# A change to a kernel

A Trainium2 kernel in Tile. Each change is traced through the code before it is run; then its result is given, and at the end why.

## The inputs

From the reference program:

~~~python
D_MODEL = 1024
BATCH = 1
SEQ = 256
DEPTH = 2
N_MIXERS = 2
HEAD_DIM = 64
N_HEADS = D_MODEL // HEAD_DIM
N_RWKV = (DEPTH + 1) // 2
N_MOBA = DEPTH // 2
DECAY_LORA = max(32, int(round(1.8 * D_MODEL ** 0.5 / 32)) * 32)
AAA_LORA = max(32, int(round(1.8 * D_MODEL ** 0.5 / 32)) * 32)
GATE_LORA = max(32, int(round(0.6 * D_MODEL ** 0.8 / 32)) * 32)
GN_EPS = HEAD_DIM * 1e-5
MOBA_BLOCK = 256
MOBA_TOPK = 3
Q_CHUNK = 128
ROPE_THETA = 10000.0
D_FF = -(-8 * D_MODEL // (3 * 256)) * 256
ALPHA = (2 * DEPTH) ** 0.25
BETA = (8 * DEPTH) ** -0.25
LN_EPS = 1e-5
kernel_name = 'rwkv7_moba_deepnorm_hybrid'
_drawn_inputs = setup_inputs
def setup_inputs(seed: int = 0) -> dict:
    key = jax.random.key(seed)
    ks = iter(jax.random.split(key, 32))
    C, H, N, F = D_MODEL, N_HEADS, HEAD_DIM, D_FF
    nrm = lambda shape, s: jax.random.normal(next(ks), shape, jnp.float32) * s
    return {
        'x': nrm((BATCH, SEQ, C), 1.0),
        'rwkv_mu': jax.random.uniform(next(ks), (N_RWKV, 6, C), jnp.float32),
        'rwkv_w_rkv': nrm((N_RWKV, 3, C, C), C ** -0.5),
        'rwkv_w0': jax.random.uniform(next(ks), (N_RWKV, C), jnp.float32, -5.0, 0.5),
        'rwkv_w1': nrm((N_RWKV, C, DECAY_LORA), C ** -0.5),
        'rwkv_w2': nrm((N_RWKV, DECAY_LORA, C), 0.5 * DECAY_LORA ** -0.5),
        'rwkv_a0': nrm((N_RWKV, C), 0.1),
        'rwkv_a1': nrm((N_RWKV, C, AAA_LORA), C ** -0.5),
        'rwkv_a2': nrm((N_RWKV, AAA_LORA, C), 0.5 * AAA_LORA ** -0.5),
        'rwkv_g1': nrm((N_RWKV, C, GATE_LORA), C ** -0.5),
        'rwkv_g2': nrm((N_RWKV, GATE_LORA, C), GATE_LORA ** -0.5),
        'rwkv_k_k': 0.85 + nrm((N_RWKV, C), 0.05),
        'rwkv_k_a': 1.0 + nrm((N_RWKV, C), 0.05),
        'rwkv_r_k': nrm((N_RWKV, H, N), 0.1),
        'rwkv_gn_g': 1.0 + nrm((N_RWKV, C), 0.05),
        'rwkv_gn_b': nrm((N_RWKV, C), 0.02),
        'rwkv_w_o': nrm((N_RWKV, C, C), BETA * C ** -0.5),
        'moba_w_qkv': nrm((N_MOBA, C, 3 * C), C ** -0.5),
        'moba_w_o': nrm((N_MOBA, C, C), BETA * C ** -0.5),
        'ffn_w_in': nrm((DEPTH, C, 2 * F), C ** -0.5),
        'ffn_w_down': nrm((DEPTH, F, C), BETA * F ** -0.5),
        'ln_mix_g': 1.0 + nrm((DEPTH, C), 0.05),
        'ln_mix_b': nrm((DEPTH, C), 0.02),
        'ln_ffn_g': 1.0 + nrm((DEPTH, C), 0.05),
        'ln_ffn_b': nrm((DEPTH, C), 0.02),
    }
def setup_inputs(seed=0):
    import zlib
    import numpy as np
    out = dict(_drawn_inputs(seed))
    spreads = {}
    factors = {'rwkv_w1': 8.0,
     'rwkv_w2': 8.0,
     'rwkv_a0': 6.288,
     'rwkv_k_k': 8.0,
     'rwkv_k_a': 5.326,
     'rwkv_gn_g': 6.049,
     'rwkv_gn_b': 8.0}
    for name, (base, spread) in spreads.items():
        noise = np.random.default_rng([zlib.crc32(name.encode()), seed]).standard_normal(out[name].shape)
        drawn = base * np.exp(spread * noise) if base else spread * noise
        out[name] = __import__('jax').numpy.asarray(drawn.astype(out[name].dtype))
    for name, factor in factors.items():
        out[name] = (out[name] * factor).astype(out[name].dtype)
    return out
~~~

## The kernel

This version passes the check below. Parts that the changes do not touch are left out, as marked.

~~~python
import math
from contextlib import ExitStack
import concourse.bass as bass
import concourse.tile as tile
from concourse import mybir
from concourse._compat import with_exitstack
F32 = mybir.dt.float32
F32R = mybir.dt.float32r
AF = mybir.ActivationFunctionType
ALU = mybir.AluOpType
AX = mybir.AxisListType
PSUM = bass.MemoryType.PSUM
D = 1024
T = 256
H = 16
HD = 64
KT = D // 128
FF = 2816
NJ = FF // 128
C = 64
NC = T // C
ALPHA = 4.0 ** 0.25
LN_EPS = 1e-5
GN_EPS = HD * 1e-5
DEC = math.exp(-0.5)
SCALE = HD ** -0.5
HALF = (slice(0, 64), slice(64, 128))
TOK = (slice(0, 128), slice(128, 256))
NSLOT = 25
RAW, SPL = 3, 4
FIRST = 2
TAIL = 4
AHEAD = 0.2
INFLIGHT = 3
TICK, WARM = 10.24 / 3, 3060
MARGIN = 0.9
FILLS = (2, 2, 2, 2, 1, 1, 1, 1)
FILLI = (0, 0, 0, 0)
FREE = 8
LAG = 2
KPS = 4
W2AT = 1
SELAT = 5
SPLITR = True
LATE = 0.93
FENCE = True
GQ = -1
GW = "T"
HELD = 0
RING = True
CUTS = (tuple(slice(*x) for x in ((0, 512), (512, 1024))), tuple(slice(*x) for x in ((0, 512), (512, 1024))),
        tuple(slice(*x) for x in ((512, 1024), (0, 512))))
OFF = ('ka', 'kb1', 'xxv')
MIXR = 'dve'
MIXA = "dve"
BON = 'pool'
BONW = 'g'
ORDERED = False
PL = {'wo0': [0, 1, 2, 3, 4, 5, 6, 7, 8, 9, 10, 11], 'qkv': [0, 1, 2, 3, 4, 5, 6, 7], 'wo1': [4, 5, 6, 7], 'v': [0, 1, 2, 3, 4, 5, 6, 7], 'in1': [2, 3]}
LD = {}
MIXV = 'dve'
MIXG = 'pool'
def LEADS(specs):
    res, n = {}, {}
    for i, x in enumerate(specs):
        k = n[x[0]] = n.get(x[0], -1) + 1
        if x[0] in LD:
            a, b, c = LD[x[0]]
            if a <= k < b:
                res[i] = c
    return res
def POOLED(specs):
    res, n = set(), {}
    for i, x in enumerate(specs):
        k = n[x[0]] = n.get(x[0], -1) + 1
        if k in PL.get(x[0], ()):
            res.add(i)
    return res
MU, W0, A0, KK, KA, RK, GNG, GNB = 0, 48, 56, 64, 72, 80, 88, 96
ORDER = mybir.DependencyInfo(mybir.DependencyClass.NoSync, mybir.DependencyReason.DATA)
class Stream:
    def __init__(self, engines, wp, slot, specs, I, gates):
        self.sync, self.act, self.dve, self.pool = engines
        self.pooled, self.hold = POOLED(specs), {}
        self.lead = LEADS(specs)
        self.wp, self.slot, self.specs, self.I, self.gates = wp, slot, specs, I, gates
        self.nl = self.nu = 0
        self.raw, self.sp, self.freed, self.done, self.ring = {}, {}, {}, {}, []
        self.split = [Event() for _ in specs]
        self.used = [Event() for _ in range(len(specs) + 1)]
    def load(self, upto):
        while self.nl < len(self.specs) and (self.nl < upto or self.specs[self.nl][1] == "native"):
# ... lines 93 to 96 left out
            else:
                raw = self.wp.tile([128, 1024], F32, tag="raw", name=f"raw{i}", bufs=RAW)
# ... lines 99 to 106 left out
    def run(self):
        for i, (name, kind, a, b, rows, src) in enumerate(self.specs):
# ... lines 109 to 115 left out
            if kind in ("native", "raw"):
                self.sp[i] = r
                self.I.reach(self.split[i], r)
                continue
            hl = []
            for t in ("hi", "lo")[:1 if kind in ("stack", "cast") else 2]:
                if kind in ("keep", "cast"):
                    x = self.slot([1024], f"{t}{i}", F32R)
                else:
                    x = self.wp.tile([128, 1024], F32R, tag=t, name=f"{t}{i}", bufs=SPL)
# ... lines 126 to 133 left out
            if kind in ("stack", "cast"):
                (self.pool.tensor_copy if kind == "cast" else self.act.copy)(out=hl[0], in_=r)
                yield hl[0]
                x = slice(rows // 3 * 2, rows)
                if kind == "stack":
                    (self.pool if i in self.pooled else self.dve).tensor_tensor(hl[0][x], r[x], hl[0][x].bitcast(F32), ALU.subtract)
                self.freed[i] = self.I.clk.ready(hl[0])
                self.sp[i] = hl
                self.I.reach(self.split[i], hl[0])
                continue
            n = 2 if name == "wo0" else 1
            c = b // n
            for j in range(n):
                self.act.copy(out=hl[0][:, :, j * c:(j + 1) * c], in_=r[:, :, j * c:(j + 1) * c])
                yield hl[0][:, :, j * c:(j + 1) * c]
                (self.pool if i in self.pooled else self.dve).tensor_tensor(hl[1][:, :, j * c:(j + 1) * c], r[:, :, j * c:(j + 1) * c],
                                       hl[0][:, :, j * c:(j + 1) * c].bitcast(F32), ALU.subtract)
            self.freed[i] = self.I.clk.ready(hl[1])
            self.sp[i] = hl
            self.I.reach(self.split[i], hl[1])
    def get(self, name):
        n = self.nu
        assert self.specs[n][0] == name, (self.specs[n][0], name)
        self.nu += 1
        self.I.reach(self.used[n])
        self.done[n - 1] = self.I.clk.free.get("PE", 0.0)
        self.freed.setdefault(n - 1, self.done[n - 1])
        yield self.split[n]
        return self.sp.pop(n)
TABLES = {AF.Sigmoid: ("sigmoid",), AF.Tanh: ("sigmoid", "exp", "silu"), AF.Exp: ("exp",), AF.Sqrt: ("sqrt",),
          AF.Silu: ("silu",)}
class Clock:
    def __init__(self):
        self.free, self.written, self.floor = {"DMA": 0.0, "ACT": 0.6, "POOL": 0.6}, {}, 0.0
        self.queue = 0.584
        self.table, self.ordered = None, ORDERED
        self.columns = {}
    @staticmethod
    def region(x):
        pitch, n = x.ap[0]
        p0, lo = divmod(x.offset, pitch)
        dims = sorted(((st, m) for st, m in x.ap[1:] if m > 1), reverse=True)
        span = [1 + sum((m - 1) * st for st, m in dims[i:]) for i in range(2)]
        period = dims[0][0] if dims and span[1] < dims[0][0] else 0
        return x.name, (p0, p0 + n, lo, lo + span[0], period, lo % period if period else 0, span[1])
    @staticmethod
    def meets(a, b):
        if a[0] >= b[1] or b[0] >= a[1] or a[2] >= b[3] or b[2] >= a[3]:
            return False
        if a[4] and a[4] == b[4]:
            d = (b[5] - a[5]) % a[4]
            return d < a[6] or a[4] - d < b[6]
        return True
    def ready(self, *aps):
        t = 0.0
        for x in aps:
            name, r = self.region(x)
            t = max([t] + [w for q, w in self.written.get(name, ()) if self.meets(q, r)])
        return t
    def write(self, x, t):
        name, r = self.region(x)
        old = [q for q in self.written.get(name, ()) if not (r[0] <= q[0][0] and q[0][1] <= r[1] and r[2] <= q[0][2]
                                                             and q[0][3] <= r[3] and not r[4])]
        self.written[name] = [q for q in old if q[0] != r] + [(r, t)]
    def low(self, t):
        tick = int(t / TICK)
        return self.columns.get(tick, 0.0) < MARGIN * WARM * (t / TICK - tick)
# ... lines 201 to 248 left out
class Engine:
    def __init__(self, tc, eng, name, clk):
        self.tc, self.eng, self.name, self.clk, self.last, self.held = tc, eng, name, clk, None, None
    def __getattr__(self, op):
        f = getattr(self.eng, op)
        def call(*args, **kw):
            ins = f(*args, **kw).ins
            self.clk.charge(self.name, op, args, kw)
            if op != "dma_start":
                held = self.last if self.clk.ordered else self.held
                if held is not None:
                    self.tc.add_manual_dep(ins, held.name, ORDER, reason="order of issue")
                self.last = ins
        return call
    def fence(self):
        if FENCE:
            self.held = self.last
class Event:
    def __init__(self):
        self.t = None
class Issue:
    def __init__(self, clk):
        self.clk, self.now, self.parts, self.n = clk, 0.0, [], 0
    def add(self, rank, gen, thin=False):
        self.parts.append([rank, self.n, 0.0, gen, self.clk.floor, thin])
        self.n += 1
    def reach(self, ev, *aps):
        ev.t = max(self.now, self.clk.ready(*aps))
    def idle(self, eng):
        return lambda: self.clk.free.get(eng, 0.0) - AHEAD
    def after(self, aps, fn, *args, rank=0):
        def part():
            yield aps
            fn(*args)
        self.add(rank, part())
    def when(self, y):
        if isinstance(y, Event):
            return y.t
        if callable(y):
            return y()
        if isinstance(y, (int, float)):
            return y
        return self.clk.ready(*(y if isinstance(y, (tuple, list)) else (y,)))
# ... lines 292 to 304 left out
def weight_specs(a):
    specs = []
    def s1(name, key, idx, kind="split", cols=128):
        specs.append((name, kind, KT, cols, 128, a[key][idx]))
    def s2(name, key, cb, kind="split"):
        for q in range(4):
            specs.append((name, kind, 2, 512, 128, a[key][cb * 4 + q]))
    def ffn(i):
        for n in range(2 * FIRST):
            specs.append((f"in{i}", "split", 4, 256, 128, a[f"w_if{i}"][n]))
        for j in range(FIRST, NJ):
            for u in range(2):
                s1(f"in{i}", f"w_in{i}", (j - FIRST) * 2 + u)
            if LAG <= j < NJ - TAIL + LAG:
                specs.append((f"down{i}", "split", 1, 1024, 128, a[f"w_dn{i}"][j - LAG]))
        for j in range(NJ - TAIL, NJ):
            specs.append((f"down{i}", "keep", 1, 1024, 128, a[f"w_dn{i}"][j]))
    for p in range(KT):
# ... lines 323 to 348 left out
def trunk(ctx, tc, a, out):
# ... lines 350 to 352 left out
    pe, sync = Engine(tc, nc.tensor, "PE", clk), Engine(tc, nc.sync, "SP", clk)
    const = ctx.enter_context(tc.tile_pool(name="const", bufs=1))
    wp = ctx.enter_context(tc.tile_pool(name="wp", bufs=2))
    sm = ctx.enter_context(tc.tile_pool(name="sm", bufs=2))
    tp = ctx.enter_context(tc.tile_pool(name="tp", bufs=NSLOT))
    pp = ctx.enter_context(tc.tile_pool(name="pp", bufs=8, space=PSUM))
    l0 = ctx.enter_context(ExitStack())
    early = ctx.enter_context(ExitStack())
    ep = early.enter_context(tc.tile_pool(name="ep", bufs=8))
    uid = [0]
    def nm(s):
        uid[0] += 1
        return f"{s}{uid[0]}"
    def bank(name):
        return pp.tile([128, 512], F32, tag="ps", name=nm(name))
    def slot(shape, name, dtype=F32):
        return tp.tile([128] + shape, dtype, tag="t4", name=nm(name))
    def early_slot(shape, name, dtype=F32):
        return ep.tile([128] + shape, dtype, tag="e4", name=nm(name))
    def half_slot(name, dtype=F32):
        return sm.tile([128, 2, T], dtype, tag="w2", name=nm(name), bufs=6)
    I = Issue(clk)
    E = {}
    def ev(name):
        return E.setdefault(name, Event())
    W = Stream((sync, act, dve, pool), wp, slot, weight_specs(a), I, {"wo0": ev(GW), **({"qkv": ev(f"hs0{NJ - 1 - GQ}")} if GQ >= 0 else {})})
    for i in range(2):
        at = [n for n, x in enumerate(W.specs) if x[0] == f"in{i}"][0]
        nxt = [n for n in range(at + 2 * FIRST, len(W.specs)) if W.specs[n][1] == "split"]
        for n in range(2 * FIRST):
            W.hold[nxt[n]] = ev(f"held{i}{n}")
    def mm(ps, lhsT, rhs, start, stop, **kw):
        pe.matmul(ps, lhsT, rhs, start=start, stop=stop, **kw)
    def tr(ps, src):
        pe.transpose(ps, src, ident)
    def table(fn, after):
        t = sm.tile([128, 1], F32, tag="tbl", name=nm("tbl"))
        act.activation(t, after, fn, bias=eps_ln, scale=0.0)
    eps_ln = const.tile([128, 1], F32, name="eps_ln")
    pool.memset(eps_ln, LN_EPS)
    eps_gn = const.tile([128, 1], F32, name="eps_gn")
    pool.memset(eps_gn, GN_EPS)
    table(AF.Sigmoid, eps_ln)
    vec = const.tile([128, 104], F32, name="vec")
# ... lines 397 to 408 left out
    cst = const.tile([128, 514], F32, name="cst")
# ... lines 410 to 413 left out
    ommu = const.tile([128, 48], F32, name="ommu")
    dve.tensor_scalar(ommu, vec[:, 0:48], -1.0, 1.0, ALU.mult, ALU.add)
    omka = const.tile([128, 8], F32, name="omka")
    dve.tensor_scalar(omka, vec[:, KA:KA + 8], -1.0, 1.0, ALU.mult, ALU.add)
    selrk = const.tile([128, KT, 2], F32, name="selrk")
    def pieces(new=slot):
        return [(new([4, T], "xhi", F32R), new([4, T], "xlo", F32R)) for _ in range(2)]
    def split(hi, lo, src, done=None, eng=dve):
        yield src
        act.copy(out=hi, in_=src)
        yield hi
        eng.tensor_tensor(lo, src, hi.bitcast(F32), ALU.subtract)
        if done is not None:
            done()
    def count(n, fn):
        left = [n]
        def call():
            left[0] -= 1
            if left[0] == 0:
                fn()
        return call
    def c4(x):
        return x.rearrange("p a (c t) -> p a c t", c=NC)
    def on(name):
        return pool if name in OFF else dve
    def a2(ps):
        return ps.rearrange("p (a t) -> p a t", a=2)
    def mm_s1(ps, w, xs, name=None):
        n = 0
        for k in range(KT):
            if name is not None and k % 2 == 0:
                yield ev(f"{name}{k // 2}")
            xh, xl = xs[k // 4]
            for ww, xx in ((w[0], xh), (w[1], xh), (w[0], xl)):
                mm(ps, ww[:, k, :], xx[:, k % 4, :], start=(n == 0), stop=(n == 3 * KT - 1))
                n += 1
            if k % 4 == 3:
                yield 0.0
    def mm_s2(ps, w, xs, k0, half, first, last):
        n = 0
        for kk in range(2):
            xh, xl = xs[(k0 + kk) // 4]
            k = (k0 + kk) % 4
            for ww, xx in ((w[0], xh), (w[1], xh), (w[0], xl)):
                mm(ps, xx[:, k, TOK[half]], ww[:, kk, :], start=(first and n == 0), stop=(last and n == 5))
                n += 1
    def load_gb(g_, b_):
        res = []
        for src in (g_, b_):
            t = slot([D], "gb")
            act.dma_start(t, bass.AP(tensor=src.tensor, offset=src.offset, ap=[[0, 128], [1, D]]))
            res.append(t)
        return res
    def turn(src, q, name):
        ps = bank(name)
        for k in range(4):
            tr(ps[:, k * 128:(k + 1) * 128], src[:, (q * 4 + k) * 128:(q * 4 + k + 1) * 128])
        return ps.rearrange("p (k t) -> p k t", k=4)
    def layer_norm(hps, x, gb, cuts, done):
        g, b = gb
        st = sm.tile([128, 3, 6], F32, tag="lnst", name=nm("lnst"))
# ... lines 475 to 479 left out
        mv = sm.tile([128, 2], F32, tag="lnmv", name=nm("lnmv"))
        dve.bn_aggr(mv, st[:, :len(cuts), :])
        rs = sm.tile([128, 1], F32, tag="lnrs", name=nm("lnrs"))
# ... lines 483 to 487 left out
        for cb in range(2):
            sl = slice(cb * 512, cb * 512 + 512)
            if cb == 1:
                dve.scalar_tensor_tensor(x[:, sl], x[:, sl], mv[:, 0:1], g[:, sl], ALU.subtract, ALU.mult)
# ... lines 492 to 494 left out
    def norm_and_turn(ev_in, hps, x, gb, xs, half, done, cuts):
        yield ev_in
        fin = count(2, lambda: I.reach(done, xs[0][1][:, :, TOK[half]], xs[1][1][:, :, TOK[half]]))
        def turned(q):
            def part():
                yield x[:, q * 512:(q + 1) * 512]
                v = turn(x, q, "tr")
                I.add(1, split(xs[q][0][:, :, TOK[half]], xs[q][1][:, :, TOK[half]], v, done=fin))
            I.add(1, part())
        yield from layer_norm(hps, x, gb, cuts, turned)
    mixed = {}
    xx = [slot([4, T], "xx") for _ in range(2)]
    def shifts():
        for u in range(4):
            q, o = u // 2, (u % 2) * 2
            yield xT[q][:, o:o + 2, :]
            pool.tensor_tensor(xx[q][:, o:o + 2, :], xT[q][:, o:o + 2, 0:T], xT[q][:, o:o + 2, 1:T + 1], ALU.subtract)
    raws = {}
    def mix(rank, name, n, new=None, first=False, eng=dve):
        xs = mixed[name] = pieces(new) if new is not None else [slot([4, T], "mix") for _ in range(2)]
        left = count(4, lambda: I.reach(ev(name), *(p for x in xs for p in (x if new is not None else (x,)))))
        def fin(u):
            I.reach(ev(f"{name}{u}"), *(x[:, (u % 2) * 2:(u % 2) * 2 + 2, :] for x in (xs[u // 2] if new is not None else xs[u // 2:u // 2 + 1])))
            left()
# ... lines 519 to 548 left out
        for u in range(4):
            I.add(rank, part(u))
    av, Ev = [slot([4, T], "a") for _ in range(2)], [slot([4, T], "E") for _ in range(2)]
    G, Gi = [slot([4, NC, C + 1], "G") for _ in range(2)], Ev
    GC = const.tile([128, KT, NC], F32, name="GC")
    def lora():
# ... lines 555 to 562 left out
        for k in range(KT):
            mm(ps, w1a1[:, k, :], xT[k // 4][:, k % 4, 1:T + 1], start=(k == 0), stop=False)
        yield mw
        for k in range(KT):
            mm(ps, mw[:, k, :], xx[k // 4][:, k % 4, :], start=False, stop=(k == KT - 1))
        I.add(1, gate(0, ps))
        I.add(1, gate(1, ps))
    def gate(n, ps):
        hr = sm.tile([128, T], F32R, tag="lr", name=nm("lr"))
        yield ps
        if n == 0:
            src = sm.tile([128, T], F32, tag="lf", name=nm("lf"), bufs=1)
            for h in HALF:
                act.activation(src[h], ps[:64], AF.Tanh)
            yield src
            act.copy(out=hr, in_=src)
        else:
            src = ps
            for h in HALF:
                act.copy(out=hr[h], in_=ps[64:])
        yield hr
        dve.tensor_tensor(hr[64:], src[64:], hr[64:].bitcast(F32), ALU.subtract)
        lst, col, done = ((Ev, W0, "w"), (av, A0, "a"))[n]
        def sigmoid(u, ps):
            for j in range(2):
                p = u * 2 + j
                act.activation(lst[p // 4][:, p % 4, :], ps[:, j * T:(j + 1) * T], AF.Sigmoid,
                               bias=vec[:, col + p:col + p + 1], scale=1.0)
            if u % 2 == 1:
                I.reach(ev(f"{done}{u // 2}"), lst[u // 2])
# ... lines 593 to 595 left out
        for u in range(4):
            zp = bank("z")
            for j in range(2):
                p = u * 2 + j
                zj, cols = zp[:, j * T:(j + 1) * T], slice(p * 128, (p + 1) * 128)
                mm(zj, hi[:, cols], hr, True, False)
                mm(zj, lo[:64, cols], hr[:64], False, True)
            I.after(zp, sigmoid, u, zp)
            yield 0.0
    def decays(g):
# ... lines 606 to 619 left out
    AR = [slot([2, NC, 2, C], "AR") for _ in range(4)]
    nsq, ksrc = [], {}
    def norms(u):
# ... lines 623 to 632 left out
        for hf in range(2):
            for j in range(2):
                h = hf * 16 + (u * 2 + j) * 2
                mm(nsq[0][:, h:h + 2], sq[:, j, TOK[hf]], sel2, True, True)
        I.reach(ev(f"ss{u}"), nsq[0])
    rn = const.tile([128, 32], F32, name="rn")
    rnT = const.tile([48, T], F32R, name="rnT")
    def rnorms():
# ... lines 641 to 652 left out
        yield ps[:16, :T]
        act.copy(out=rnT[:16], in_=ps[:16, :T])
        yield rnT[:16]
        dve.tensor_tensor(rnT[32:], ps[:16, :T], rnT[:16].bitcast(F32), ALU.subtract)
        I.reach(ev("rn"), rnT)
    def weigh(u):
# ... lines 659 to 667 left out
        for j, x in enumerate(ksrc[u]):
            js = slice(0, 2) if len(ksrc[u]) == 1 else j
            dve.tensor_tensor(kg[g][:, o:o + 2, :][:, js], x, w[:, js], ALU.mult)
        I.reach(ev(f"ka{u}"), kg[g][:, o:o + 2, :])
        yield ev(f"G{g}")
        yield I.idle("DVE")
        for hp in range(2):
            r = HALF[hp]
            on(f"kb{hp}").tensor_tensor(KB[u][r, :, :, hp, :], c4(kg[g][r, o:o + 2, :]), c4(Gi[g][r, o:o + 2, :]), ALU.mult)
        yield I.idle("DVE")
        on("av").tensor_tensor(av[g][:, o:o + 2, :], av[g][:, o:o + 2, :], Gi[g][:, o:o + 2, :], ALU.mult)
        I.reach(ev(f"kd{u}"), KB[u], av[g][:, o:o + 2, :])
    SC = SCh = None
    BKt = [slot([2, 2, NC, C], "BKt") for _ in range(4)]
    KB = [slot([2, NC, 2, C], "KB") for _ in range(4)]
    sb = const.tile([128, 2, 16], F32, name="sb")
    rk = {}
    def keys(q):
# ... lines 686 to 688 left out
        for j in range(2):
            mm(rb[:, j * T:(j + 1) * T], lora2[2][0][:, q * 2 + j, :], rnT, True, True)
        kk = kkr[g][:, o:o + 2, :]
        yield rb
        dve.tensor_tensor(kk, kk, a2(rb), ALU.mult)
        yield ev(f"G{g}")
        for j in range(2):
            dve.scalar_tensor_tensor(AR[q][:, j, :, 0, :], kkr[g][:, o + j, :].rearrange("p (c t) -> p c t", c=NC),
                                     -1.0, G[g][:, o + j, :, 0:C], ALU.mult, ALU.mult)
        yield ev(f"kd{q}")
        for hp in range(2):
            r = HALF[hp]
            on(f"kk{hp}").tensor_tensor(KB[q][r, :, :, 1 - hp, :], c4(kkr[g][r, o:o + 2, :]), c4(av[g][r, o:o + 2, :]), ALU.mult)
        I.reach(ev(f"kb{q}"), KB[q], AR[q][:, :, :, 0, :])
    def receptance(q, ps):
        g, o = q // 2, (q % 2) * 2
        yield ps
        yield ev(f"G{g}")
        r = a2(ps)
        dve.tensor_tensor(AR[q][:, :, :, 1, :], c4(r), G[g][:, o:o + 2, :, 1:C + 1], ALU.mult)
        I.reach(ev(f"ar{q}"), AR[q][:, :, :, 1, :])
        yield ev(f"ka{q}")
        yield I.idle("DVE")
        rk[q] = half_slot("rk")
        dve.tensor_tensor(rk[q], r, kg[g][:, o:o + 2, :], ALU.mult)
        I.reach(ev(f"rk{q}"), rk[q])
    def scores(q):
        yield ev(f"kb{q}")
        yield ev(f"ar{q}")
        yield ev("SC")
        fin = count(4, lambda: I.reach(ev(f"sc{q}"), SC[:, :, q * 2:q * 2 + 2]))
        def done(j, hp, ps):
            dve.tensor_tensor(SC[:, hp, q * 2 + j], ps.rearrange("p (c t) -> p c t", c=NC),
                              mask[:, None, :].to_broadcast([128, NC, 128]), ALU.mult)
            fin()
        for j in range(2):
            for hp in range(2):
                rs = HALF[hp]
                ps = bank("sc")
                for c in range(NC):
                    mm(ps[:, c * 128:(c + 1) * 128], KB[q][rs, j, c].rearrange("p o t -> p (o t)"),
                       AR[q][rs, j, c].rearrange("p o t -> p (o t)"), True, True)
                I.after(ps, done, j, hp, ps)
                yield 0.0
    def transposed(q):
        yield ev(f"sc{q}")
        def done(j, ps):
            act.copy(out=BKt[q][:, j].rearrange("p a c t -> p c a t"), in_=ps.rearrange("p (c a t) -> p c a t", c=NC, a=2))
        for j in range(2):
            ps = bank("bkt")
            for c in range(NC):
                tr(ps[:, c * 128:(c + 1) * 128], KB[q][:, j, c].rearrange("p o t -> p (o t)"))
            I.after(ps, done, j, ps)
            yield 0.0
    def bonus_sums():
        ps = bank("bonus")
        for q in range(4):
            yield ev(f"rk{q}")
            for hf in range(2):
                for j in range(2):
                    p = q * 2 + j
                    mm(ps[:, hf * 16 + p * 2:hf * 16 + p * 2 + 2], rk[q][:, j, TOK[hf]], selrk[:, p, :], True, True)
        yield ps[:, :32]
        act.copy(out=sb, in_=ps[:, :32].rearrange("p (a h) -> p a h", a=2))
        I.reach(ev("sb"), sb)
    def blk(hp, d, d2):
        r = 64 * (1 - hp) + 32 * d
        return SCh[r:r + 32, hp, :, 32 * d2:32 * d2 + 32]
    def inverse():
        LT, TT, TN = slot([32, 32], "LT"), slot([32, 32], "TT"), slot([32, 32], "TN")
        tmp = sm.tile([128, 256], F32, tag="tmp", name="tmp", bufs=1)
# ... lines 760 to 784 left out
        for hp in range(2):
            I.add(4, merge(hp, TN, nps, tps), True)
        for hp in range(2):
            r = 64 * (1 - hp)
            dve.transpose(TN[r:r + 32].rearrange("t h s -> t s h"), TT[32 * hp:32 * hp + 32])
            I.reach(ev(f"TN{hp}"), TN[r:r + 32])
            yield I.idle("DVE")
        for d in (1, 0):
            for hp in range(2):
                q = 2 * d + hp
                dve.transpose(blk(hp, d, d).rearrange("s h t -> s t h"),
                              TT[32 * q:32 * q + 32].rearrange("p s t -> p t s"))
                I.reach(ev(f"back{d}{hp}"), blk(hp, d, d))
                yield I.idle("DVE")
    ready = count(4, lambda: I.reach(ev("T"), SC))
    def merge(hp, TN, nps, tps):
        r = 64 * (1 - hp)
        lo, hi = slice(r, r + 32), slice(r + 32, r + 64)
        parts = [(q, slice(q * 16, q * 16 + 16)) for q in range(2)]
        yield ev(f"TN{hp}")
        for q, hs in parts:
            for i in range(16):
                mm(nps[q][hi, i * 32:(i + 1) * 32], blk(hp, 0, 1)[:, q * 16 + i, :], TN[lo, q * 16 + i, :], True, True)
            I.after(nps[q][hi], lambda q, hs: act.copy(out=TN[hi, hs, :], in_=nps[q][hi].rearrange("p (h s) -> p h s", h=16)), q, hs)
        yield from fill(FILLI[hp])
        yield ev(f"back1{hp}")
        def done(q, hs):
            act.copy(out=blk(hp, 0, 1)[:, hs, :], in_=tps[q][lo].rearrange("p (h s) -> p h s", h=16))
            ready()
        for q, hs in parts:
            yield TN[hi, hs, :]
            for i in range(16):
                mm(tps[q][lo, i * 32:(i + 1) * 32], TN[hi, q * 16 + i, :], blk(hp, 1, 1)[:, q * 16 + i, :], True, True)
            I.after(tps[q][lo], done, q, hs)
        yield from fill(FILLI[2 + hp])
    vt = [slot([D], "v") for _ in range(2)]
    UV = [slot([2, KT, HD], "UV") for _ in range(NC)]
    yt = [slot([H, HD], "y") for _ in range(2)]
    filled = [0]
    def fill(n=1):
        for _ in range(n):
            k = filled[0]
            if k == 16 - FREE:
                return
            filled[0] += 1
            I.reach(ev(f"go{k}"))
            yield ev(f"fill{k}")
    def recurrence():
        S, zs, sp, fins = [None, None], [None, None], [None, None], {}
        group = [(f, i, f * 4 + i, slice(i * 64, (i + 1) * 64)) for f in range(2) for i in range(4)]
        def each(f):
            for i in range(4):
                for hp in range(2):
                    yield i, f * 4 + i, slice(i * 64, (i + 1) * 64), hp, HALF[hp], HALF[1 - hp]
        def z_done(f, z):
            zs[f] = sm.tile([128, 4, HD], F32, tag="zs", name=nm("zs"))
            act.copy(out=zs[f], in_=z[:, :256].rearrange("p (h d) -> p h d", h=4))
            I.reach(ev(f"zs{f}"), zs[f])
        def step_z(f, c):
            if c > 0:
                yield S[f]
            z = bank("z")
            for i, p, ds, hp, vr, ur in each(f):
                mm(z[ur, ds], SC[vr, hp, p, c, 0:64], UV[c][vr, hp, p, :], start=True, stop=(c == 0))
                if c > 0:
                    mm(z[ur, ds], AR[p // 2][vr, p % 2, c, 0, :], S[f][vr, i, :], start=False, stop=True)
            E[f"zs{f}"] = Event()
            I.after(z[:, :256], z_done, f, z)
        def u_done(f, c, u):
            for hp, cp in ((0, dve.tensor_copy), (1, act.copy)):
                ur = HALF[1 - hp]
                cp(out=UV[c][ur, hp, f * 4:f * 4 + 4, :], in_=u[ur, :256].rearrange("p (h d) -> p h d", h=4))
            I.reach(ev(f"u{f}"), UV[c][:, :, f * 4:f * 4 + 4, :])
        def step_u(f, c):
            yield ev(f"zs{f}")
            u = bank("u")
            for i, p, ds, hp, vr, ur in each(f):
                mm(u[ur, ds], SC[ur, hp, p, c, 0:64], zs[f][ur, i, :], True, True)
            E[f"u{f}"] = Event()
            I.after(u[:, :256], u_done, f, c, u)
        def s_done(f, c, s):
            Sn = sm.tile([128, 4, HD], F32, tag=f"S{f}", name=nm("S"))
            sv = s[:, :256].rearrange("p (a d) -> p a d", a=4)
            gc = GC[:, f * 4:f * 4 + 4, c:c + 1].to_broadcast([128, 4, HD])
            if c == 0:
                dve.tensor_tensor(Sn, sv, gc, ALU.mult)
            else:
                dve.tensor_tensor(Sn, sv, S[f], ALU.add)
                dve.tensor_tensor(Sn, Sn, gc, ALU.mult)
            S[f] = Sn
            I.reach(ev(f"S{f}"), Sn)
        def step_s(f, c):
            yield ev(f"u{f}")
            s = bank("s")
            for i, p, ds, hp, vr, ur in each(f):
                mm(s[vr, ds], BKt[p // 2][:, p % 2, hp, c, :], UV[c][:, hp, p, :], True, True)
            E[f"S{f}"] = Event()
            I.after(s[:, :256], s_done, f, c, s)
        def y_done(f, c, y):
            y3 = yt[c // 2].rearrange("p (h a) d -> p a h d", a=2)
            for hp in range(2):
                act.copy(out=y3[HALF[c % 2], hp, f * 4:f * 4 + 4], in_=y[HALF[hp], :256].rearrange("p (h d) -> p h d", h=4))
            fins[f, c // 2]()
        def step_y(f, c, Sc):
            yield ev(f"u{f}")
            if c % 2 == 0:
                fins[f, c // 2] = count(2, lambda: I.reach(ev(f"y{c // 2}{f}"), yt[c // 2]))
            y = bank("y")
            for i, p, ds, hp, vr, ur in each(f):
                if c > 0:
                    mm(y[vr, ds], AR[p // 2][vr, p % 2, c, 1, :], Sc[vr, i, :], start=True, stop=False)
                mm(y[vr, ds], SC[:, hp, p, c, 64:128], UV[c][:, hp, p, :], start=(c == 0), stop=True)
            I.after(y[:, :256], y_done, f, c, y, rank=1)
        yield ev("T")
        for hp in range(2):
            yield ev(f"back0{hp}")
        old = [None, None]
        for c in range(NC):
            for f in range(2):
                g, e = 1 - f, c - 1 + f
                if c > 0:
                    yield ev(f"S{f}")
                old_f = S[f]
                yield from fill((8 if c < 2 else 16) - FREE - filled[0])
                yield ev(f"v{f}{c // 2}")
                yield from step_z(f, c)
                if 0 <= e < NC - 1:
                    yield from step_s(g, e)
                yield from fill(FILLS[2 * c + f])
                yield from step_u(f, c)
                if e >= 0:
                    yield from step_y(g, e, old[g])
                old[f] = old_f
        yield from step_y(1, NC - 1, old[1])
    gT, Q = [slot([4, T], "gT") for _ in range(2)], [slot([4, T], "Q") for _ in range(2)]
    def bonus():
        yield ev("sb")
        yield ev(BONW)
        for hf in range(2):
            for f in range(2):
                yield ev(f"v{f}{hf}")
            v3 = vt[hf].rearrange("p (h d) -> p h d", h=H)
            for f in range(2):
                hs = slice(f * 8, f * 8 + 8)
                beng = dict(pool=pool, dve=dve)[BON]
                if BON == "dve":
                    yield I.idle("DVE")
                beng.tensor_tensor(v3[:, hs], v3[:, hs], sb[:, hf, hs, None].to_broadcast([128, 8, HD]), ALU.mult)
            yield ev("g")
            for q in range(2):
                yield vt[hf][:, q * 512:(q + 1) * 512]
                v = turn(vt[hf], q, "bo")
                yield v
                yield I.idle("DVE")
                for k in range(4):
                    i = GNB + q * 4 + k
                    dve.scalar_tensor_tensor(Q[q][:, k, TOK[hf]], v[:, k, :], vec[:, i:i + 1], gT[q][:, k, TOK[hf]],
                                             ALU.add, ALU.mult)
                yield Q[q][:, :, TOK[hf]]
                gs, i = gT[q][:, :, TOK[hf]], GNG + q * 4
                pool.tensor_tensor(gs, gs, vec[:, i:i + 4, None].to_broadcast([128, 4, 128]), ALU.mult)
                I.reach(ev(f"Q{hf}{q}"), Q[q][:, :, TOK[hf]], gs)
    xs0 = pieces()
    def group_norm(hf, f):
        st = sm.tile([128, 8, 6], F32, tag="gst", name=nm("gst"))
        mv = sm.tile([128, 8, 2], F32, tag="gmv", name=nm("gmv"))
        rs = sm.tile([128, 8], F32, tag="grs", name=nm("grs"))
        y = yt[hf][:, f * 8:f * 8 + 8, :]
        yield ev(f"y{hf}{f}")
        for h0 in range(0, 8, 4):
            yield I.idle("DVE")
            for h in range(h0, h0 + 4):
                dve.bn_stats(st[:, h, :], y[:, h, :])
            for h in range(h0, h0 + 4):
                dve.bn_aggr(mv[:, h, :], st[:, h, :])
        yield mv
        act.activation(rs, mv[:, :, 1], AF.Sqrt, bias=eps_gn, scale=1.0)
        dve.tensor_tensor(y, y, mv[:, :, 0:1].to_broadcast([128, 8, HD]), ALU.subtract)
        yield rs
        dve.reciprocal(rs, rs)
        dve.tensor_tensor(y, y, rs[:, :, None].to_broadcast([128, 8, HD]), ALU.mult)
        yield y
        yield ev(f"Q{hf}{f}")
        v = turn(yt[hf].rearrange("p h d -> p (h d)"), f, "yt")
        yield v
        m = sm.tile([128, 4, 128], F32, tag="w2", name=nm("yg"), bufs=6)
# ... lines 971 to 975 left out
    def k_done(u, ps):
# ... lines 977 to 982 left out
        if u < KPS:
            if u > 0:
                act.copy(out=kg[g][:, o:o + 2, :], in_=ps)
            else:
                for j in range(2):
                    act.copy(out=kg[g][:, o + j, :], in_=ps[j])
            ksrc[u] = [kg[g][:, o:o + 2, :]]
        else:
            ksrc[u] = [ps] if u > 0 else ps
        I.reach(ev(f"k{u}"), *ksrc[u])
    def v_part(ps, w, hf, q, kks=(0, 1)):
        for kk in kks:
            k = q * 2 + kk
            xh, xl = mixed["xv"][k // 4]
            for n, (ww, xx) in enumerate(((w[0], xh), (w[1], xh), (w[0], xl))):
                mm(ps, xx[:, k % 4, TOK[hf]], ww[:, kk, :], start=(k + n == 0), stop=(k + n == KT + 1))
    def v_done(hf, cb, ps):
        act.copy(out=vt[hf][:, cb * 512:(cb + 1) * 512], in_=ps)
        for c in (2 * hf, 2 * hf + 1):
            for hp in range(2):
                act.copy(out=UV[c][HALF[hp], hp, cb * 4:cb * 4 + 4],
                         in_=ps[HALF[c % 2], :].rearrange("p (h a d) -> p a h d", a=2, d=HD)[:, hp])
        I.reach(ev(f"v{cb}{hf}"), vt[hf][:, cb * 512:(cb + 1) * 512],
                *(x[:, :, cb * 4:cb * 4 + 4] for x in UV[2 * hf:2 * hf + 2]))
    hgs = slot([3, T], "hg", F32R)
    def gates(n, rows, ps):
        yield ps[:rows, :T]
        x = half_slot("sg")[:rows, 0, :]
        act.activation(x, ps[:rows, :T], AF.Sigmoid)
        yield x
        act.copy(out=hgs[:rows, n * 2, :], in_=x)
        yield hgs[:rows, n * 2, :]
        if n == 0:
            dve.tensor_tensor(hgs[:, 1, :], x, hgs[:, 0, :].bitcast(F32), ALU.subtract)
        else:
            dve.tensor_tensor(hgs[32:64, 2, :], x[32:64], hgs[32:64, 2, :].bitcast(F32), ALU.subtract)
        I.reach(ev(f"hg{n}"), hgs[:rows, n:n * 2 + 1, :] if n else hgs[:, 0:2, :])
    def g_done(u, ps):
        act.copy(out=gT[u // 2][:, (u % 2) * 2:(u % 2) * 2 + 2, :], in_=a2(ps))
        if u == 3:
            I.reach(ev("g"), *gT)
    def dense0():
        nonlocal SC, SCh
        for u in range(4):
            if u == 0:
# ... lines 1028 to 1031 left out
                for n in range(4):
                    yield ev(f"mx{n}")
                    for j in range(2):
                        for k in range(2):
                            mm(ps[j], w[j][:, n * 2 + k, :], raws[n][:, k, :], start=(n + k == 0), stop=(n + k == 4))
                        yield 0.0
            else:
                ps = a2(bank("k"))
                for j in range(2):
                    w = yield from W.get("k")
                    yield from mm_s1(ps[:, j, :], w, mixed["xk"], "xk")
            I.after(ps, k_done, u, ps)
            for at, name, ns in ((W2AT, "w2", (0, 1)), (SELAT, "sel", (2,))):
                if u == at // 2:
# ... lines 1046 to 1058 left out
        scp = l0.enter_context(tc.tile_pool(name="scp", bufs=1))
        SC = scp.tile([128, 2, KT, NC, 128], F32, name="SC")
        SCh = SC.rearrange("p a h c t -> p a (h c) t")
        I.reach(ev("SC"))
        yield ev("xv")
        mix(3, "xg", 5, eng=dict(pool=pool, dve=dve)[MIXG])
# ... lines 1065 to 1070 left out
        for hf in range(2):
            I.after(ps[hf], v_done, hf, 0, ps[hf])
        yield ev("xg")
        for n, rows in enumerate((128, 96)):
            w = yield from W.get("g1")
            ps = bank("g1")
            for k in range(KT):
                mm(ps[:rows, :T], w[:, k, :], mixed["xg"][k // 4][:, k % 4, :], start=(k == 0), stop=(k == KT - 1))
            I.add(1, gates(n, rows, ps))
            yield 0.0
# ... lines 1081 to 1084 left out
        for u in range(4):
            ps = bank("g")
            for j in range(2):
                p = u * 2 + j
                for n, (ww, xx_) in enumerate(((g2[0][0], hgs[:, 0, :]), (g2[0][1], hgs[:, 0, :]), (g2[0][0], hgs[:, 1, :]),
                                               (g2[1][0], hgs[:96, 2, :]))):
                    mm(ps[:, j * T:(j + 1) * T], ww[:, 0, p * 128:(p + 1) * 128], xx_, start=(n == 0), stop=(n == 3))
                yield 0.0
            I.after(ps, g_done, u, ps)
        ws = []
        for _ in range(4):
            ws.append((yield from W.get("v")))
        n = 0
        for hf in range(2):
            ps = bank("v")
            for q in range(4):
                for kk in range(2):
# ... lines 1102 to 1107 left out
                    yield 0.0
            I.after(ps, v_done, hf, 1, ps)
        yield ev("xy00")
        xtok = [slot([D], "xtok") for _ in range(2)]
# ... lines 1112 to 1135 left out
    def ffn(i, xs, evs, finish):
        hs, acc = {}, [[None] * 2 for _ in range(2)]
        fp = pools["fp"]
        def hidden(j, ps):
            yield ps
            sg = fp.tile([128, T], F32, tag="silu", name=nm("silu"))
# ... lines 1142 to 1144 left out
            hh, hl = (fp.tile([128, T], F32R, tag=t, name=nm(t), bufs=max(TAIL, LAG + 1) + 1) for t in ("hh", "hl"))
# ... lines 1146 to 1148 left out
            if j == NJ - 1:
                act.fence()
                dve.fence()
                table(AF.Sqrt, hh.bitcast(F32)[:, 0:1])
        def down(j, w, hf, cuts=(slice(0, 512), slice(512, 1024))):
            hh, hl = hs[j]
            n = 0
            for ww, xx in ((w[0], hh), (w[1], hh), (w[0], hl)):
                for sl in cuts:
                    c0 = sl.start % 512
                    mm(acc[hf][sl.start // 512][:, c0:c0 + sl.stop - sl.start], xx[:, TOK[hf]], ww[:, 0, sl],
                       start=(j == 0 and n == 0), stop=(j == NJ - 1 and n == 2))
                n += 1
# ... lines 1162 to 1164 left out
        def hidden_half(hf, ps):
            v = ps.rearrange("p (j u c) -> p u j c", u=2, c=128)
            yield ps
            sg = sm.tile([128, FIRST, 128], F32, tag="w2", name=nm("sg"), bufs=6)
# ... lines 1169 to 1181 left out
        for hf in range(2):
            ps = bank("gn")[:, :FIRST * 256]
            for n in range(2 * FIRST):
# ... lines 1185 to 1190 left out
                for k in range(4):
                    xh, xl = xs[q]
                    for ww, xx in ((ws[n][0], xh), (ws[n][1], xh), (ws[n][0], xl)):
                        mm(ps[:, j * 256:(j + 1) * 256], xx[:, k, TOK[hf]], ww[:, k, :],
                           start=(q + m == 0), stop=(q == 1 and m == 11))
                        m += 1
# ... lines 1197 to 1200 left out
        for j in range(FIRST, NJ):
# ... lines 1202 to 1206 left out
            if j == FIRST:
                for hf in range(2):
                    for cb in range(2):
                        acc[hf][cb] = bank("acc")
            if LAG <= j < NJ - TAIL + LAG:
                w = yield from W.get(f"down{i}")
                yield ev(f"hs{i}{j - LAG}")
                for hf in range(2):
                    down(j - LAG, w, hf)
        ws = []
        for _ in range(TAIL):
            ws.append((yield from W.get(f"down{i}")))
        for hf in range(2):
            for sl in CUTS[0]:
                for n in range(TAIL):
                    yield ev(f"hs{i}{NJ - TAIL + n}")
                    down(NJ - TAIL + n, ws[n], hf, (sl,))
            finish(hf, acc[hf])
    att = {}
    def rope(ps, dst, hf, done):
# ... lines 1227 to 1229 left out
        m = fp.tile([128, 2, 8, HD], F32, tag="ro", name=nm("ro"))
        dve.tensor_tensor(m[:, 0], v, att["cos"][:, hf, None, :].to_broadcast([128, 8, HD]), ALU.mult)
        for s in range(2):
            dve.tensor_tensor(m[:, 1, :, s * 32:(s + 1) * 32], v[:, :, (1 - s) * 32:(2 - s) * 32],
# ... lines 1234 to 1238 left out
        yield t
        act.copy(out=dst[:, :, TOK[hf]], in_=t)
        I.reach(done, dst[:, :, TOK[hf]])
    def head(h):
        fp = pools["fp"]
        p, hp = h // 2, h % 2
        g, o, rs = p // 4, p % 4, HALF[hp]
        for n in ("q0", "q1", "k0", "k1"):
            yield ev(f"{n}{g}")
# ... lines 1248 to 1251 left out
        qT, kT = att["q"][g], att["k"][g]
        mm(ps[:, 0:128], qT[rs, o, 0:128], kT[rs, o, 0:128], True, True)
        mm(ps[:, 128:384], qT[rs, o, 128:256], kT[rs, o, :], True, True)
        yield ps[:, :384]
        s = fp.tile([128, 384], F32, tag="sc", name=nm("sc"), bufs=4)
        dve.scalar_tensor_tensor(s, ps[:, :384], SCALE, att["causal"], ALU.mult, ALU.add)
        mx = sm.tile([128, 2], F32, tag="nmx", name=nm("nmx"), bufs=4)
        sums = sm.tile([128, 2], F32, tag="sums", name=nm("sums"), bufs=4)
        parts = ((0, slice(0, 128)), (1, slice(128, 384)))
        for i, sl in parts:
            dve.tensor_reduce(mx[:, i:i + 1], s[:, sl], AX.X, ALU.max, negate=True)
# ... lines 1263 to 1276 left out
        pt = fp.tile([128, 384], F32, tag="pt", name=nm("pt"), bufs=4)
        act.copy(out=pt, in_=tp_[:, :384])
        yield pt
        if hp == 0:
# ... lines 1281 to 1283 left out
        po, va = att[p], att["v"]
        mm(po[rs, 0:256], va[0][:, h * 64:(h + 1) * 64], pt[:, 0:256], start=True, stop=False, skip_group_check=True)
        mm(po[rs, 128:256], va[1][:, h * 64:(h + 1) * 64], pt[:, 256:384], start=False, stop=True,
           skip_group_check=True)
        I.reach(ev(f"pv{h}"))
        I.reach(ev(f"head{h}"))
# ... lines 1290 to 1293 left out
    def dense1(xs, xtok):
        fp = pools["fp"]
        cs1 = fp.tile([128, 640], F32, tag="cs1", name="cs1", bufs=1)
# ... lines 1297 to 1306 left out
        def va_done(cb, ps, hf):
            act.copy(out=va[hf][:, cb * 512:(cb + 1) * 512], in_=ps)
            if hf == 1:
                I.reach(ev(f"va{cb}"), *(x[:, cb * 512:(cb + 1) * 512] for x in va))
        def qkv_done(cb, ps, hf):
            if cb >= 4:
                I.after(ps, va_done, cb - 4, ps, hf)
            else:
                n = "qk"[cb // 2]
                I.add(1, rope(ps, att[n][cb % 2], hf, ev(f"{n}{hf}{cb % 2}")))
# ... lines 1317 to 1339 left out
        def out_part(hf, q, cb):
            mm_s2(res[hf][cb], ws[q, cb], ats, q * 2, hf, q == 0, q == 3)
# ... lines 1342 to 1360 left out
    def dense():
        xs, xtok = yield from dense0()
        clk.ordered = False
        l0.close()
        pools["fp"] = ctx.enter_context(tc.tile_pool(name="fp", bufs=2))
        gb = load_gb(a["ln_ffn_g"][0], a["ln_ffn_b"][0])
        xn = pieces()
        def finish0(hf, ps):
            I.add(1, norm_and_turn(ev(f"f0{hf}"), ps, xtok[hf], gb, xn, hf, ev(f"x2{hf}"), CUTS[0]))
            I.reach(ev(f"f0{hf}"), *ps)
# ... lines 1371 to 1373 left out
        def last(hf, ps):
            def store(cb):
                for n in range(2):
                    sl = slice(cb * 512 + n * 256, cb * 512 + n * 256 + 256)
                    (sync, act)[n].dma_start(out[0, TOK[hf], sl], xtok[hf][:, sl])
            yield from layer_norm(ps, xtok[hf], gb1, CUTS[0], store)
        yield from ffn(1, xs, [ev("x30"), ev("x31")], lambda hf, ps: I.add(1, last(hf, ps)))
    def start():
        mix(0, "xk", 2, early_slot, True)
        yield from shifts()
        I.reach(ev("xx"), *xx)
        mix(2, "xr", 0, early_slot, eng=dict(pool=pool, dve=dve)[MIXR])
        yield ev("xr")
        for p in range(KT):
            pool.tensor_scalar(selrk[:, p, :], sel2, vec[:, RK + p:RK + p + 1], None, ALU.mult)
# ... lines 1389 to 1410 left out
_INS = ['x', 'rwkv_mu', 'rwkv_w_rkv', 'rwkv_w0', 'rwkv_w1', 'rwkv_w2', 'rwkv_a0', 'rwkv_a1', 'rwkv_a2',
# ... lines 1412 to 1433 left out
def _layout(inp):
    import numpy as np
    def s1(w, n=128):
        return w.reshape(KT, 128, w.shape[1] // n, n).transpose(2, 1, 0, 3).reshape(w.shape[1] // n, 128, KT * n)
    def s2(w):
        return w.reshape(4, 2, 128, w.shape[1] // 512, 512).transpose(3, 0, 2, 1, 4).reshape(-1, 128, 1024)
# ... lines 1440 to 1448 left out
    d["w_g1a"], d["w_g1b"] = s1(inp["rwkv_g1"][0][:, :128]), s1(np.tile(inp["rwkv_g1"][0][:, 128:], (1, 3)), 96)
    d["w_g2a"], d["w_g2b"] = inp["rwkv_g2"][0][:128], np.tile(inp["rwkv_g2"][0][128:], (3, 1))
# ... lines 1451 to 1460 left out
def _arrays(inputs):
    import numpy as np
    d = _layout({n: np.asarray(inputs[n]) for n in _INS})
    d.update(_constants())
    return {n: np.ascontiguousarray(v) for n, v in d.items()}
def kernel(**inputs):
# ... lines 1467 to 1470 left out
    for n, v in _arrays(inputs).items():
        arrays[f"in_{n}_dram"] = v
        aps[n] = nc.dram_tensor(f"in_{n}_dram", v.shape, mybir.dt.from_np(v.dtype), kind="ExternalInput").ap()
    o = nc.dram_tensor("out_0_dram", (1, T, D), F32, kind="ExternalOutput").ap()
# ... lines 1475 to 1479 left out
~~~

## The check

Each version is built for the chip and then run in the instruction-level simulator with its race detector on. The run must end, and the outputs must be finite and agree with the reference within bounds. A version can fail by a data race, a semaphore race, a deadlock, NaN or inf, wrong values, a read of memory that it has not written, or a refusal by the build. The simulator fills memory that was never written with NaN and refuses most reads of bytes that still belong to an earlier tile. Tile gives a tile its slot at its first write; tiles of one tag take their slots in the order in which the code first writes them, while other ready work may be reordered; a deadlock over slots is found when the kernel is built.

## Change 1, to the kernel above

~~~diff
--- before.py
+++ after.py
@@ -26,10 +26,10 @@
 SCALE = HD ** -0.5
 HALF = (slice(0, 64), slice(64, 128))
 TOK = (slice(0, 128), slice(128, 256))
-NSLOT = 25
+NSLOT = 24
 RAW, SPL = 3, 4
 FIRST = 2
-TAIL = 4
+TAIL = 5
 AHEAD = 0.2
 INFLIGHT = 3
 TICK, WARM = 10.24 / 3, 3060
@@ -830,26 +830,31 @@
             I.reach(ev(f"go{k}"))
             yield ev(f"fill{k}")
     def recurrence():
-        S, zs, sp, fins = [None, None], [None, None], [None, None], {}
-        group = [(f, i, f * 4 + i, slice(i * 64, (i + 1) * 64)) for f in range(2) for i in range(4)]
+        S, zs, fins, zy = [None, None], [None, None], {}, {}
         def each(f):
             for i in range(4):
                 for hp in range(2):
                     yield i, f * 4 + i, slice(i * 64, (i + 1) * 64), hp, HALF[hp], HALF[1 - hp]
         def z_done(f, z):
             zs[f] = sm.tile([128, 4, HD], F32, tag="zs", name=nm("zs"))
-            act.copy(out=zs[f], in_=z[:, :256].rearrange("p (h d) -> p h d", h=4))
+            for hp, cp in ((0, act.copy), (1, dve.tensor_copy)):
+                cp(out=zs[f][HALF[1 - hp]], in_=z[hp])
             I.reach(ev(f"zs{f}"), zs[f])
         def step_z(f, c):
             if c > 0:
                 yield S[f]
-            z = bank("z")
+            if f == 0:
+                zy[c] = [bank("z").rearrange("p (f h d) -> p f h d", f=2, d=HD) for _ in range(2)]
+            z = [x[:, f] for x in zy[c]]
             for i, p, ds, hp, vr, ur in each(f):
-                mm(z[ur, ds], SC[vr, hp, p, c, 0:64], UV[c][vr, hp, p, :], start=True, stop=(c == 0))
                 if c > 0:
-                    mm(z[ur, ds], AR[p // 2][vr, p % 2, c, 0, :], S[f][vr, i, :], start=False, stop=True)
+                    mm(z[hp][:, i, :], AR[p // 2][vr, p % 2, c].rearrange("p a t -> p (a t)"), S[f][vr, i, :],
+                       start=(f == i == 0), stop=False, skip_group_check=True)
+                mm(z[hp][HALF[0], i, :], SC[vr, hp, p, c, 0:64], UV[c][vr, hp, p, :], start=(c == f == i == 0),
+                   stop=False, skip_group_check=True)
             E[f"zs{f}"] = Event()
-            I.after(z[:, :256], z_done, f, z)
+            z = [x[HALF[0]] for x in z]
+            I.after(z, z_done, f, z)
         def u_done(f, c, u):
             for hp, cp in ((0, dve.tensor_copy), (1, act.copy)):
                 ur = HALF[1 - hp]
@@ -883,28 +888,24 @@
         def y_done(f, c, y):
             y3 = yt[c // 2].rearrange("p (h a) d -> p a h d", a=2)
             for hp in range(2):
-                act.copy(out=y3[HALF[c % 2], hp, f * 4:f * 4 + 4], in_=y[HALF[hp], :256].rearrange("p (h d) -> p h d", h=4))
+                act.copy(out=y3[HALF[c % 2], hp, f * 4:f * 4 + 4], in_=y[hp])
             fins[f, c // 2]()
-        def step_y(f, c, Sc):
+        def step_y(f, c):
             yield ev(f"u{f}")
             if c % 2 == 0:
                 fins[f, c // 2] = count(2, lambda: I.reach(ev(f"y{c // 2}{f}"), yt[c // 2]))
-            y = bank("y")
+            y = [x[HALF[1], f] for x in zy[c]]
             for i, p, ds, hp, vr, ur in each(f):
-                if c > 0:
-                    mm(y[vr, ds], AR[p // 2][vr, p % 2, c, 1, :], Sc[vr, i, :], start=True, stop=False)
-                mm(y[vr, ds], SC[:, hp, p, c, 64:128], UV[c][:, hp, p, :], start=(c == 0), stop=True)
-            I.after(y[:, :256], y_done, f, c, y, rank=1)
+                mm(y[hp][:, i, :], SC[:, hp, p, c, 64:128], UV[c][:, hp, p, :], start=(c == f == i == 0), stop=True, skip_group_check=True)
+            I.after(y, y_done, f, c, y, rank=1)
         yield ev("T")
         for hp in range(2):
             yield ev(f"back0{hp}")
-        old = [None, None]
         for c in range(NC):
             for f in range(2):
                 g, e = 1 - f, c - 1 + f
                 if c > 0:
                     yield ev(f"S{f}")
-                old_f = S[f]
                 yield from fill((8 if c < 2 else 16) - FREE - filled[0])
                 yield ev(f"v{f}{c // 2}")
                 yield from step_z(f, c)
@@ -913,9 +914,8 @@
                 yield from fill(FILLS[2 * c + f])
                 yield from step_u(f, c)
                 if e >= 0:
-                    yield from step_y(g, e, old[g])
-                old[f] = old_f
-        yield from step_y(1, NC - 1, old[1])
+                    yield from step_y(g, e)
+        yield from step_y(1, NC - 1)
     gT, Q = [slot([4, T], "gT") for _ in range(2)], [slot([4, T], "Q") for _ in range(2)]
     def bonus():
         yield ev("sb")
~~~

### Trace

1. The diff, hunk by hunk.
- Hunk 1: `NSLOT` 25→24 (pool `tp`, tag "t4"). `TAIL` 4→5: one more "keep" down weight per FFN (two `slot` tiles, hi and lo), `hh`/`hl` `bufs` 5→6, new loop bounds in `ffn` and `weight_specs`.
- Hunk 2, `z_done`: `zs[f]` is filled by two copies, ScalarE for hp=0 and VectorE for hp=1, both reading partitions 0-63 of `z[hp]`.
- Hunk 2, `step_z`: two "ps" banks `zy[c]` per chunk, one per hp, shared by f=0 and f=1; the AR matmul writes 128 partitions; new `start` flags.
- Hunk 3: `step_y` takes no bank and accumulates into `zy[c][hp][HALF[1], f]`; `y_done` reads `y[hp]`.
- Hunks 3 and 4: `old`, `old_f` and the `Sc` argument go.

2. Layout. A bank is 512 fp32, viewed `f=2, h=4, d=64`; region (f,i) is columns f·256+i·64 to +64. `AR[..][vr, p % 2, c]` flattened is `[64, 128]`, contiguous. Columns 0-63 (a=0) feed output partitions 0-63, the z term; columns 64-127 (a=1) feed partitions 64-127, the y term. It starts on the same partitions `vr` as `S[f][vr, i, :]`. Each bank takes K=64 matmuls of one row half only, since `vr` follows hp.

3. Order of issue, with `g, e = 1 - f, c - 1 + f`.
- (c=0,f=0), e=-1: z(0,0), u(0,0).
- (0,1), g=0, e=0: z(1,0), s(0,0), u(1,0), y(0,0).
- (1,0), g=1, e=0: z(0,1), s(1,0), u(0,1), y(1,0).
- (3,1), e=3: z(1,3), no s, u(1,3), y(0,3); then y(1,3).
Per bank pair `zy[c]` the order is z(0,c), z(1,c), y(0,c), y(1,c). The Trainium skill, PSUM — Partial Sum Buffer, states that matmuls start and complete in program order, and that `first_mm` clears the bits of the whole bank on the quadrants written. A matmul without it overwrites where the bit is clear and adds where it is set.

4. Chunk 0. Does any group meet stale bits? `start=(c == f == i == 0)` is true at i=0 for hp=0 and for hp=1, since `each` yields both, so each bank gets one start. That matmul writes `HALF[0]` and clears quadrants 0-1. Regions i=1..3 and all of f=1 use other columns, find clear bits and overwrite. Partitions 64-127 stay untouched until y(0,0), whose start at i=0 clears quadrants 2-3 only. The remaining y regions overwrite, y(1,0) included, because nothing wrote columns 256-511 there after the clear. Both `zs` and `yt` receive one product, as before.

5. Chunks 1 to 3. `start=(f == i == 0)` on the 128-partition AR matmul clears all four quadrants. At c=1, f=0, i=0: AR overwrites columns 0-63, then the SC matmul (`start` false since c≠0) adds on partitions 0-63. At i=3, AR overwrites columns 192-255. At f=1 there is no start, columns 256-511 are still clear, AR overwrites. y(0,c) and y(1,c) then add onto set bits on partitions 64-127. No later start falls on the pair, so the sums survive; c=3 runs the same way.

6. Is the state the right one? The old `step_y(g, e, old[g])` used `old_f = S[f]`, taken after `yield ev(f"S{f}")` at the trip of (f,c). `step_z(f, c)` reads `S[f]` at that trip, before its `step_s`: s(0,c) follows in (c,1), s(1,c) in (c+1,0). It is the same tile. The a=1 half is written by `receptance`; `scores` yields `ev(f"ar{q}")`, and the recurrence starts behind `ev("T")`, with `inverse` partly left out. The old `step_y` read the same bytes, and Tile tracks the read of the `AR` tile.

7. Copies. `zs[f][HALF[1 - hp]]` matches the `ur` that `step_u` reads. ScalarE moves partitions 0-63 to 64-127 for hp=0; VectorE copies 0-63 to 0-63 from the other bank, one PSUM input, fp32. `y_done` reads partitions 64-127, shape `[64,4,64]`, into `y3[HALF[c % 2], hp, ...]`. `I.after` is given a list, which `when` unpacks. Every region read was written in steps 4 and 5. ScalarE reading z(0,c) and TensorE writing z(1,c) share bank and quadrant; they lie in one tile, whose same-bank pairs of two engines Tile serializes.

8. Neighbouring TensorE writes. In y, K=128 matmuls write one bank while z wrote it with K=64. y(0,c) waits on `u{0}`, downstream of `zs`, but y(0,c) follows z(1,c) by queue order with s and u between. At c=0 they write different quadrants. At c>0 the AR matmul of z(1,c) shares quadrants 2-3, at other columns, and a full-row matmul uses the same rows as the K=64 one, so these are not disjoint row tiles. The split by hp keeps the two row halves in separate banks.

9. Trace order of the removed waits. `z_done(f)` for chunk c is traced before `step_u` (`yield ev(f"zs{f}")`). `y_done` reads its own pair, so a late trace harms nothing. `stop=False` leaves the z group open while it is read; a synchronised read of a partial sum is allowed by the hardware, and every new matmul carries `skip_group_check=True`.

10. PSUM slots, `bufs=8`. `zy[c]` lives until y_done(1,c), in trip (c+1,0), so two pairs overlap: 4 banks, plus `u` and `s`: 6. Two banks remain for fill work, such as `v`, `g`, `bo` and `yt`. These are released by copies (`v`, `g`) or VectorE operations (`bo`, `yt`) that, by the data they read, do not wait on the recurrence's later steps. The printed lines show no cycle; the fill loop is partly left out.

11. `TAIL=5`. Specs give "split" downs for j=2..18, weights 0..16, then keeps 17..21; `ffn` has the same bounds and `down(NJ - TAIL + n, ...)` covers 17..21, with `stop` at j=21. `hh` needs hs17..21 live together, 5 of 6 buffers. Keeps take 10 "t4" slots; with `xtok` 2, `gb` 2, `xs` 4 and `xn` 4 these come to 22 of 24, tiles in left-out lines not counted. SBUF: minus 4 KiB for the slot, plus 2 KiB for `hh`/`hl`.

12. `NSLOT=24` in layer 0. Is the peak of live "t4" tiles 25? The diff removes no `slot` tile. Slots are taken at first write, and `AR`, `KB`, `BKt`, `UV`, `vt`, `yt`, `gT`, `Q` and the mixes overlap at times set by `mix`, `decays`, `dense0` and `weight_specs`, which are partly left out. A firm peak cannot be formed. `AR` is now freed earlier, at z instead of y. The question stays open.

13. Weighing. The accumulation bits, state, partitions and FFN bounds close. The riskiest new access is the start-less AR matmul at f=1, closed by `start=(f == i == 0)` clearing all four quadrants of each bank. The open risks, in order: a slot deadlock at build from `NSLOT = 24` or the longer-lived banks, then an objection to the open groups. Neither follows from a printed line. The forecast is a pass.

Verdict before the run: it passes the check (chance of passing: 66 in 100).

### Result

The version passed the check.

## Why change 1 passed

A near version failed with a data race:

~~~text
PsumBankConflict: PSUM bank conflict (core 0): PE WRITE(z176_1588) and the earlier PE WRITE(z176_1588) both use PSUM bank 2, partitions 0-31, and nothing orders them: the earlier instruction is PE instruction #778 and engine PE is only synchronized with PE instructions through #730. PSUM collision: two Tensor Engine matmuls from different row tiles (stationary operands at SBUF partitions 0 and 64, tiling mode 64x64) write the same PSUM bank quadrant (partitions 0-63 and 0-63) without ordering. The PE array runs different row tiles of one tiling mode concurrently; on trn2 this is NRT error 1004 (PSUM_COLLISION) at 4 or more fp32 columns per matmul and silently wrong sums at 1-2 columns.
[cut]
~~~

From that version to this one (the hunks that bear on the fault; one other is left out):

~~~diff
--- before.py
+++ after.py
@@ -839,17 +839,21 @@
             zs[f] = sm.tile([128, 4, HD], F32, tag="zs", name=nm("zs"))
             for hp, cp in ((0, act.copy), (1, dve.tensor_copy)):
-                cp(out=zs[f][HALF[1 - hp]], in_=z[:, hp])
+                cp(out=zs[f][HALF[1 - hp]], in_=z[hp])
             I.reach(ev(f"zs{f}"), zs[f])
         def step_z(f, c):
             if c > 0:
                 yield S[f]
-            zy[f, c] = z = bank("z").rearrange("p (a h d) -> p a h d", a=2, d=HD)
+            if f == 0:
+                zy[c] = [bank("z").rearrange("p (f h d) -> p f h d", f=2, d=HD) for _ in range(2)]
+            z = [x[:, f] for x in zy[c]]
             for i, p, ds, hp, vr, ur in each(f):
                 if c > 0:
-                    mm(z[:, hp, i, :], AR[p // 2][vr, p % 2, c].rearrange("p a t -> p (a t)"), S[f][vr, i, :], start=True, stop=False,
-                       skip_group_check=True)
-                mm(z[HALF[0], hp, i, :], SC[vr, hp, p, c, 0:64], UV[c][vr, hp, p, :], start=(c == 0), stop=True, skip_group_check=True)
+                    mm(z[hp][:, i, :], AR[p // 2][vr, p % 2, c].rearrange("p a t -> p (a t)"), S[f][vr, i, :],
+                       start=(f == i == 0), stop=False, skip_group_check=True)
+                mm(z[hp][HALF[0], i, :], SC[vr, hp, p, c, 0:64], UV[c][vr, hp, p, :], start=(c == f == i == 0),
+                   stop=False, skip_group_check=True)
             E[f"zs{f}"] = Event()
-            I.after(z[HALF[0]], z_done, f, z[HALF[0]])
+            z = [x[HALF[0]] for x in z]
+            I.after(z, z_done, f, z)
         def u_done(f, c, u):
             for hp, cp in ((0, dve.tensor_copy), (1, act.copy)):
@@ -890,7 +895,7 @@
             if c % 2 == 0:
                 fins[f, c // 2] = count(2, lambda: I.reach(ev(f"y{c // 2}{f}"), yt[c // 2]))
-            y = zy[f, c][HALF[1]]
+            y = [x[HALF[1], f] for x in zy[c]]
             for i, p, ds, hp, vr, ur in each(f):
-                mm(y[:, hp, i, :], SC[:, hp, p, c, 64:128], UV[c][:, hp, p, :], start=(c == 0), stop=True, skip_group_check=True)
+                mm(y[hp][:, i, :], SC[:, hp, p, c, 64:128], UV[c][:, hp, p, :], start=(c == f == i == 0), stop=True, skip_group_check=True)
             I.after(y, y_done, f, c, y, rank=1)
         yield ev("T")
~~~

The weakest place is the z accumulation in `step_z`. `each` alternates hp, and `vr` is `HALF[hp]`, so successive trips of the loop take their stationary operands from SBUF partitions 0 and 64: two row tiles. Both now write output partitions `HALF[0]`.

The near version put both into one bank, `mm(z[HALF[0], hp, i, :], SC[vr, hp, p, c, 0:64], ...)`. Its message reports two PE writes to one `z` tile, tiling mode 64x64, partitions 0-63 twice. That shape fits this SC matmul at hp=0 and hp=1, likely in chunk 0.

The rule comes from the message, and the Trainium skill, PSUM — Partial Sum Buffer, agrees: TensorE writes from different row tiles of one tiling mode into one bank × quadrant collide, and it is up to software to synchronize them.

The line that holds is `zy[c] = [bank("z")... for _ in range(2)]`, indexed as `z[hp]`: each row half gets its own tile and so its own bank. The original kernel also used one bank, but `z[ur, ds]` sent hp=0 to partitions 64-127 and hp=1 to 0-63, different quadrants.

Sharing a bank between f=0 and f=1, on disjoint columns 0-255 and 256-511, is kept right in chunks 1 to 3 by `start=(f == i == 0)`, one clear per bank. In chunk 0 `start=(c == f == i == 0)` clears each bank once for partitions 0-63, in z, and once for partitions 64-127, in y. Behaviour on the chip: not run.

The trace in hindsight. Steps 2 and 8 decided it: one row half per bank, by the split on hp. Steps 4 and 5 closed the written-bits; step 13 ranked those riskiest, while the near run failed on row tiles.

Step 11 rounds the slot down to 4 KiB, while `G`, of shape `[4, NC, C + 1]`, makes a slot of tag "t4" at least 4,160 bytes per partition.

The pass settles the slot doubts at `NSLOT = 24` and `bufs=8`, and the doubt over the open groups. Steps 6, 10 and 12 rested on left-out lines (`inverse`, the fill loop, the layer-0 peak); the count of 22 in step 11 assumed left-out parts of `ffn` and `dense1`. Step 8's claim on K=128 against K=64 writes was an inference.

To carry over. When a change moves the outputs of matmuls of one tiling mode whose stationary operands start at partitions 0 and 64, check that the two row tiles never write the same PSUM bank and quadrant without ordering: giving each its own PSUM tile is one cure. When groups open at once then share a bank, check that one `start` covers each bank × quadrant and that the groups use disjoint columns.
